# A change to a kernel

A Trainium2 kernel in Tile. Each change is traced through the code before it is run; then its result is given, and at the end why.

## The inputs

From the reference program:

~~~python
D_MODEL = 1024
BATCH = 1
SEQ = 256
DEPTH = 2
N_MIXERS = 2
ATTN_HEADS = 16
ATTN_HEAD_DIM = D_MODEL // ATTN_HEADS
ROT_DIM = ATTN_HEAD_DIM // 4
ROPE_THETA = 500000.0
MOBA_BLOCK = 256
MOBA_TOPK = 3
Q_CHUNK = 64
MLSTM_HEADS = 8
MLSTM_QK_DIM = D_MODEL // (2 * MLSTM_HEADS)
MLSTM_V_DIM = D_MODEL // MLSTM_HEADS
MLSTM_CHUNK = 64
GATE_SOFTCAP = 15.0
MLSTM_IN_WIDTH = 2 * MLSTM_HEADS * MLSTM_QK_DIM + MLSTM_HEADS * MLSTM_V_DIM + D_MODEL + 2 * MLSTM_HEADS
D_FF = ((8 * D_MODEL + 3 * 256 - 1) // (3 * 256)) * 256
RMS_EPS = 1e-6
kernel_name = "hybrid_moba_mlstm_swiglu"
_drawn_inputs = setup_inputs
def setup_inputs(seed: int = 0) -> dict:
    key = jax.random.key(seed)
    ks = jax.random.split(key, 16)
    n_attn = (DEPTH + 1) // 2
    n_mlstm = DEPTH // 2
    out_scale = (2 * DEPTH) ** -0.5
    def dense(k, shape, fan_in, scale=1.0):
        return jax.random.normal(k, shape, jnp.float32) * (scale * fan_in ** -0.5)
    def gain(k, shape):
        return 1.0 + 0.02 * jax.random.normal(k, shape, jnp.float32)
    x = jax.random.normal(ks[0], (BATCH, SEQ, D_MODEL), jnp.float32)
    attn_norm = gain(ks[1], (n_attn, D_MODEL))
    attn_w_qkv = dense(ks[2], (n_attn, D_MODEL, 3 * D_MODEL), D_MODEL)
    attn_w_o = dense(ks[3], (n_attn, D_MODEL, D_MODEL), D_MODEL, out_scale)
    mlstm_norm = gain(ks[4], (n_mlstm, D_MODEL))
    mlstm_w_in = dense(ks[5], (n_mlstm, D_MODEL, MLSTM_IN_WIDTH), D_MODEL)
    i_bias = 0.1 * jax.random.normal(ks[6], (n_mlstm, MLSTM_HEADS), jnp.float32)
    f_bias = (jnp.linspace(3.0, 6.0, MLSTM_HEADS, dtype=jnp.float32)[None, :]
              + 0.1 * jax.random.normal(ks[7], (n_mlstm, MLSTM_HEADS), jnp.float32))
    mlstm_b_gates = jnp.concatenate([i_bias, f_bias], axis=-1)
    mlstm_head_norm = gain(ks[8], (n_mlstm, D_MODEL))
    mlstm_w_out = dense(ks[9], (n_mlstm, D_MODEL, D_MODEL), D_MODEL, out_scale)
    ffn_norm = gain(ks[10], (DEPTH, D_MODEL))
    ffn_w_gate_up = dense(ks[11], (DEPTH, D_MODEL, 2 * D_FF), D_MODEL)
    ffn_w_down = dense(ks[12], (DEPTH, D_FF, D_MODEL), D_FF, out_scale)
    final_norm = gain(ks[13], (D_MODEL,))
    return {"x": x, "attn_norm": attn_norm, "attn_w_qkv": attn_w_qkv, "attn_w_o": attn_w_o,
            "mlstm_norm": mlstm_norm, "mlstm_w_in": mlstm_w_in, "mlstm_b_gates": mlstm_b_gates,
            "mlstm_head_norm": mlstm_head_norm, "mlstm_w_out": mlstm_w_out,
            "ffn_norm": ffn_norm, "ffn_w_gate_up": ffn_w_gate_up, "ffn_w_down": ffn_w_down,
            "final_norm": final_norm}
def setup_inputs(seed=0):
    import zlib
    import numpy as np
    out = dict(_drawn_inputs(seed))
    spreads = {}
    factors = {'attn_norm': 8.0,
     'mlstm_norm': 4.339,
     'mlstm_head_norm': 8.0,
     'ffn_norm': 4.773,
     'final_norm': 2.739}
    for name, (base, spread) in spreads.items():
        noise = np.random.default_rng([zlib.crc32(name.encode()), seed]).standard_normal(out[name].shape)
        drawn = base * np.exp(spread * noise) if base else spread * noise
        out[name] = __import__('jax').numpy.asarray(drawn.astype(out[name].dtype))
    for name, factor in factors.items():
        out[name] = (out[name] * factor).astype(out[name].dtype)
    return out
~~~

## The kernel

This version passes the check below. Parts that the changes do not touch are left out, as marked.

~~~python
# ... lines 1 to 4 stand in the diff
from concourse import mybir
from concourse._compat import with_exitstack
F32 = mybir.dt.float32
F32R = mybir.dt.float32r
BF16 = mybir.dt.bfloat16
AF = mybir.ActivationFunctionType
ALU = mybir.AluOpType
PSUM = bass.MemoryType.PSUM
P = 128
S = 256
NF = 8
# ... lines 16 to 29 stand in the diff
    def outer(name):
        return [(name + "*", k, 0) for k in range(NF)]
    def ffn(l):
        n = outer(f"gu{l}")
        nd = 0
        for j in range(4, NJ):
            while nd <= j - LAG and j >= 6:
                n.append((f"d{l}", nd // 2, nd % 2))
                nd += 1
            n += each(f"gu{l}", [j])
        return n + [(f"d{l}", i // 2, i % 2) for i in range(nd, NJ)]
    n = outer("aqk") + each("av", (0, 1)) + each("aqk", (4, 5, 6)) + each("av", (2,)) + each("aqk", (7,))
    n += each("av", (3,)) + each("ao", range(4)) + ffn(0)
    n += outer("mqk") + each("mv", (0, 1)) + each("mo", (0, 1)) + each("mv", (2, 3)) + each("mo", (2, 3))
# ... lines 44 to 56 stand in the diff
    acc_pool = ctx.enter_context(tc.tile_pool(name="acc", bufs=4, space=PSUM))
    ctx.enter_context(tc.manual_schedule(engines={mybir.EngineType.PE}))
    def ps_tile():
        return ps_pool.tile([P, 512], F32, name="ps", tag="ps")
    def acc_tile():
        return acc_pool.tile([P, 512], F32, name="acc", tag="acc")
    warm = const.tile([P, S], BF16, name="warm")
    nc.gpsimd.memset(warm, 0.0)
    wps = acc_tile()
    for _ in range(WARM):
# ... lines 67 to 89 stand in the diff
        for c in range(len(split), min(upto, len(names))):
# ... lines 91 to 97 stand in the diff
                    n0.feed(c)
            split[c] = (wh, wl)
    def unit(name, i, h, look=LOOK):
        c = index[(name, i, h)]
        prefetch(c + 1 + look)
        return split[c]
# ... lines 104 to 106 left out
    ident = tab_t[:, C_ID:C_ID + P]
    meancol = const.tile([P, 1], F32, name="meancol")
    nc.gpsimd.memset(meancol, 1.0 / 1024.0)
    mhalf = const.tile([P, 2], F32, name="mhalf")
    nc.gpsimd.memset(mhalf, -0.5)
    def mm(o, lhsT, rhs, start, stop):
        nc.tensor.matmul(o, lhsT=lhsT, rhs=rhs, start=start, stop=stop, skip_group_check=True)
    def mm3(o, a, b, start, stop):
        mm(o, a[0], b[0], start, False)
        mm(o, a[0], b[1], False, False)
        mm(o, a[1], b[0], False, stop)
    class Norm:
        def __init__(self, col):
            self.col = col
            self.h = xp.tile([P, NF, S], F32R, name="xh", tag="xh")
            self.l = xp.tile([P, NF, S], F32R, name="xl", tag="xl")
            self.ssum = None
            self.order = ExitStack()
        def feed(self, f):
            wc = vt[:, self.col + f:self.col + f + 1]
            nc.scalar.activation(self.h[:, f], X[:, f], AF.Copy, scale=wc)
            nc.vector.scalar_tensor_tensor(out=self.l[:, f], in0=X[:, f], scalar=wc,
                                           in1=self.h[:, f].bitcast(F32), op0=ALU.mult, op1=ALU.subtract)
        def square(self, f):
            if self.ssum is None:
                self.ssum = sm.tile([P, S], F32, name="ssum", tag="ssum", bufs=1)
                nc.gpsimd.tensor_mul(self.ssum, X[:, f], X[:, f])
            else:
                sq = sm.tile([P, S], F32, name="sq", tag="sq")
                nc.gpsimd.tensor_mul(sq, X[:, f], X[:, f])
                nc.gpsimd.tensor_add(self.ssum, self.ssum, sq)
        def mean(self):
            ms = acc_tile()
# ... lines 140 to 144 left out
        def rows(self):
            pb = acc_tile()
            for t in range(2):
                nc.tensor.transpose(pb[:, t * P:(t + 1) * P], self.r[:, t:t + 1].to_broadcast([P, P]), ident)
            self.R = sm.tile([P, S], F32, name="R", tag="R")
            nc.scalar.copy(self.R, pb[:, 0:S])
        def R2(self):
            return self.R.unsqueeze(1).to_broadcast([P, 2, S])
        def x(self, f):
            return (self.h[:, f], self.l[:, f])
        def xt(self, f, t):
            return (self.h[:, f, t * P:(t + 1) * P], self.l[:, f, t * P:(t + 1) * P])
    def pair_block(name, i, n, bank):
        for k in range(NF):
            if k % 4 == 0:
                u = unit(name, i, k // 4)
            for g in range(2):
                o = (k % 4) * S + g * P
                mm3(bank[:, g * S:(g + 1) * S], (u[0][:, o:o + P], u[1][:, o:o + P]), n.x(k),
                    k == 0 and g == 0, k == NF - 1)
            yield
    def first_block(name, n):
        banks = [ps_tile() for _ in range(4)]
        for k in range(NF):
            u = unit(name + "*", k, 0)
            for i in range(4):
                for g in range(2):
                    o = i * S + g * P
                    mm3(banks[i][:, g * S:(g + 1) * S], (u[0][:, o:o + P], u[1][:, o:o + P]), n.x(k),
# ... lines 174 to 185 stand in the diff
                u = unit(name, i0 + k // 4, k // 2 % 2)
            for t in range(2):
# ... lines 188 to 214 stand in the diff
        for f in fs:
            o = f * P
            mm3(acc[f // 2][:, (f % 2) * S:(f % 2 + 1) * S], (u[0][:, o:o + P], u[1][:, o:o + P]), rhs,
                first and f % 2 == 0, last)
    def out_steps(acc, name, i, src):
        for b in range(4):
            if i == 0:
                acc.append(acc_tile())
            if b == 0:
                u, rhs = unit(name, i // 2, i % 2), src.pop(i)
            out_tiles(acc, u, rhs, i == 0, False, fs=(2 * b, 2 * b + 1))
            yield
    def residual(acc, b):
# ... lines 228 to 293 stand in the diff
    nc.gpsimd.tensor_copy(idb, ident)
    triu = tab_t[:, C_TRIU:C_TRIU + P]
    tris = tab_t[:, C_TRIS:C_TRIS + P]
    sel = const.tile([P, 8], F32R, name="sel")
    nc.gpsimd.tensor_copy(sel, tab_t[:, C_ID2:C_ID2 + 8])
    AR = const.tile([P, 384], F32R, name="AR")
    nc.gpsimd.memset(AR.bitcast(F32), 0.0)
    def stacks(pool, mv, bufs, ubufs=2):
        u = pool.tile([P, 1024], F32R, name="u", tag="u", bufs=ubufs)
        nc.scalar.copy(u[:, 0:512], mv)
        nc.vector.tensor_sub(u[:, 512:1024], mv, u[:, 0:512].bitcast(F32))
        st = pool.tile([P, 2, 768], F32R, name="stk", tag="stk", bufs=bufs)
        for hh in range(2):
            r = slice(hh * 64, hh * 64 + 64)
            nc.sync.dma_start(out=st[0:64, hh].bitcast(F32), in_=u[r, 0:768].bitcast(F32))
            nc.sync.dma_start(out=st[64:128, hh, 0:512].bitcast(F32), in_=u[r, 512:1024].bitcast(F32))
            nc.sync.dma_start(out=st[64:128, hh, 512:768].bitcast(F32), in_=u[r, 0:256].bitcast(F32))
        return st
    def dots(o, T, a0, na, m0, nm):
        a = T[:, 256 + a0:256 + a0 + na]
        mm(o, a, T[:, m0:m0 + nm], True, False)
        mm(o, a, T[:, 512 + m0:512 + m0 + nm], False, True)
    with ExitStack() as actx:
        ap = actx.enter_context(tc.tile_pool(name="attn", bufs=3))
        ap1 = actx.enter_context(tc.tile_pool(name="attn1", bufs=1))
# ... lines 319 to 322 left out
        VT = ap1.tile([P, 2, 16, P], F32R, name="VT")
        swap = [8 + i if i < 8 else i - 8 if i < 16 else i for i in range(32)]
        st = {}
        def rotary(hp, bank):
            b3 = bank.rearrange("p (g t) -> p g t", g=2)
# ... lines 328 to 365 stand in the diff
            pt = pr.pop(h)
# ... lines 367 to 372 stand in the diff
            nc.vector.tensor_sub(pl, tp[:, 0:384], ph.bitcast(F32))
            pT[h] = (ph, pl)
        ot = {}
        pair = {}
        def values(h):
            hp, hh = h // 2, h % 2
            if hh == 0:
                pair[hp] = ps_tile()
            po = pair[hp]
            c = hh * S
            a = pT.pop(h)
            mm(po[:, c:c + S], VT[:, 0, h], a[0][:, 0:S], True, False)
            mm(po[:, c:c + S], VT[:, 0, h], a[1][:, 0:S], False, False)
            mm(po[:, c + P:c + S], VT[:, 1, h], a[0][:, S:384], False, False)
# ... lines 387 to 392 stand in the diff
                nc.scalar.copy(o[r, :], po[q, hh * S:(hh + 1) * S])
                nc.vector.tensor_add(o[r, :], po[r, hh * S:(hh + 1) * S], o[r, :])
            oh = ap.tile([P, S], F32R, name="oh", tag="oh", bufs=4)
            ol = ap.tile([P, S], F32R, name="ol", tag="ol", bufs=4)
            nc.scalar.copy(oh, o)
            nc.vector.tensor_sub(ol, o, oh.bitcast(F32))
            ot[hp] = (oh, ol)
# ... lines 400 to 423 stand in the diff
                                 n.R2())
            s = fp.tile([P, S], F32, name="sil", tag="sil", bufs=2)
            nc.scalar.activation(s, t[:, 0:S], AF.Silu)
            hd = fp.tile([P, S], F32, name="hd", tag="hd", bufs=2)
            nc.vector.tensor_mul(hd, s, t[:, S:512])
            hh = fp.tile([P, S], F32R, name="hh", tag="hh", bufs=7)
            hl = fp.tile([P, S], F32R, name="hl", tag="hl", bufs=7)
            nc.scalar.copy(hh, hd)
            nc.vector.tensor_sub(hl, hd, hh.bitcast(F32))
            hid[j] = (hh, hl)
        banks = first_block(f"gu{l}", n)
        for j in range(4):
# ... lines 436 to 444 stand in the diff
                down(nd)
                nd += 1
            b = ps_tile() if j > 4 else acc_tile()
# ... lines 448 to 458 stand in the diff
        mp = mctx.enter_context(tc.tile_pool(name="ml", bufs=2))
        m1 = mctx.enter_context(tc.tile_pool(name="ml1", bufs=1))
        VV = m1.tile([P, 2, 8, 258], F32R, name="VV")
        nc.gpsimd.memset(VV[:, :, :, 128:129].bitcast(F32), 1.0)
        nc.gpsimd.memset(VV[:, :, :, 257:258].bitcast(F32), 0.0)
        og = m1.tile([P, 2, 1024], F32, name="og")
        nc.scalar.activation(dummy, dummy, AF.Exp)
        banks = first_block("mqk", n)
        mst = {}
        for hp in range(4):
            qkt = m1.tile([P, 512], F32, name=f"mqk{hp}")
            nc.vector.tensor_mul(qkt.rearrange("p (g t) -> p g t", g=2),
                                 banks[hp].rearrange("p (g t) -> p g t", g=2), n.R2())
# ... lines 472 to 480 stand in the diff
                vh = VV[:, t, 4 * i:4 * i + 4, 0:P]
                vl = VV[:, t, 4 * i:4 * i + 4, 129:257]
                nc.scalar.activation(vh, src, AF.Copy, scale=n.r[:, t:t + 1])
                nc.vector.scalar_tensor_tensor(out=vl, in0=src, scalar=n.r[:, t:t + 1], in1=vh.bitcast(F32),
                                               op0=ALU.mult, op1=ALU.subtract)
        G = m1.tile([P, 2, 16], F32, name="G")
        logf = m1.tile([P, 2, 8], F32, name="logf")
        bias = m1.tile([P, 3, 8], F32, name="bias")
        em = m1.tile([P, 2, 8], F32, name="em")
# ... lines 490 to 499 stand in the diff
            e = m1.tile([P, 2, 8], F32, name="ge")
            nc.vector.scalar_tensor_tensor(out=e, in0=gf, scalar=-1.0, in1=gf, op0=ALU.mult, op1=ALU.max)
            nc.scalar.activation(e, e, AF.Exp, scale=-1.0)
            d = m1.tile([P, 2, 8], F32, name="gd")
            z = m1.tile([P, 2, 8], F32, name="gz")
            nc.vector.tensor_scalar(d, e, 2.0, None, op0=ALU.add)
            nc.vector.reciprocal(d, d)
            nc.vector.tensor_mul(z, e, d)
            z2 = m1.tile([P, 2, 8], F32, name="gz2")
            nc.vector.tensor_mul(z2, z, z)
            p = m1.tile([P, 2, 8], F32, name="gpoly")
            nc.gpsimd.tensor_scalar(p, z2, 2.0 / 15.0, 2.0 / 13.0, op0=ALU.mult, op1=ALU.add)
            for c in (11, 9, 7, 5, 3, 1):
                nc.gpsimd.tensor_mul(p, p, z2)
                nc.gpsimd.tensor_scalar(p, p, 2.0 / c, None, op0=ALU.add)
            nc.gpsimd.tensor_mul(p, p, z)
            nc.vector.scalar_tensor_tensor(out=logf, in0=gf, scalar=0.0, in1=p, op0=ALU.min, op1=ALU.subtract)
        zrow = m1.tile([8, S], F32, name="zrow")
        nc.gpsimd.memset(zrow, 0.0)
        mrow = m1.tile([8, S], F32, name="mrow")
        frow = m1.tile([8, S], F32, name="frow")
        def gates_2():
            fp = ps_tile()
            mm(fp[:, 0:16], triu, logf.rearrange("p a b -> p (a b)"), True, True)
# ... lines 524 to 530 left out
            rows = m1.tile([8, 512], F32, name="rows", tag="rows")
            nc.scalar.copy(rows, rp[0:8, :])
            nc.vector.tensor_tensor_scan(mrow, rows[:, 0:S], rows[:, S:512], 0.0, ALU.add, ALU.max)
            for t in range(2):
                sl = slice(t * P, (t + 1) * P)
# ... lines 536 to 541 left out
        def gates_3():
# ... lines 543 to 547 left out
        def heads_e(h):
            ep = ps_tile()
            mm(ep[:, 0:384], sel[:, h:h + 1].to_broadcast([P, P]), AR, True, False)
            mm(ep[:, 0:S], idb, emask, False, True)
            E = mp.tile([P, 384], F32, name="E", tag="E", bufs=2)
            for i, b in enumerate((1, 0, 2)):
                nc.scalar.activation(E[:, i * P:(i + 1) * P], ep[:, i * P:(i + 1) * P], AF.Exp,
                                     bias=bias[:, b, h:h + 1])
            pmat[h] = E
        def heads_a(h):
            E = pmat[h]
            T = mst[h // 2][:, h % 2]
            sp = ps_tile()
            dots(sp[:, P:384], T, 0, P, 0, S)
            dots(sp[:, 0:P], T, P, P, P, P)
            nc.vector.scalar_tensor_tensor(out=E, in0=sp[:, 0:384], scalar=0.125, in1=E, op0=ALU.mult, op1=ALU.mult)
            ph = mp.tile([P, 384], F32R, name="mph", tag="mph", bufs=3)
            pl = mp.tile([P, 384], F32R, name="mpl", tag="mpl", bufs=3)
            nc.scalar.copy(ph, E)
            nc.vector.tensor_sub(pl, E, ph.bitcast(F32))
            pmat[h] = (ph, pl)
        ym = {}
        hpre = {}
        def heads_b(h, t):
            if t == 0:
                hpre[h] = (mp.tile([P, 2, 129], F32, name="hpre", tag="hpre", bufs=2),
                           sm.tile([P, 8], F32, name="hsc", tag="hsc", bufs=3))
            ph, pl = pmat[h]
            hp_, sc = hpre[h]
            sq = mp.tile([P, P], F32, name="hsq", tag="hsq", bufs=1)
            ssq, d2, rs = sc[:, 0:2], sc[:, 2:4], sc[:, 4:6]
            blocks = ((P, 0),) if t == 0 else ((S, 0), (0, 1))
            nb = ps_tile()
            for i, (o, s) in enumerate(blocks):
                mm(nb[:, 0:258], ph[:, o:o + P], VV[:, s, h], i == 0, False)
                mm(nb[:, 0:258], pl[:, o:o + P], VV[:, s, h], False, i == len(blocks) - 1)
            nc.scalar.copy(hp_[:, t], nb[:, 128:257])
            nc.vector.tensor_add(hp_[:, t, 1:129], nb[:, 0:P], hp_[:, t, 1:129])
            nc.scalar.activation(sq, hp_[:, t, 1:129], AF.Square, scale=128.0 ** -0.5, accum_out=ssq[:, t:t + 1])
            if t == 0:
                return
            nc.vector.tensor_mul(d2, hp_[:, :, 0], hp_[:, :, 0])
            nc.vector.tensor_tensor(out=d2, in0=d2, in1=em[:, :, h], op=ALU.max)
            nc.vector.scalar_tensor_tensor(out=rs, in0=d2, scalar=EPS, in1=ssq, op0=ALU.mult, op1=ALU.add)
            nc.gpsimd.tensor_tensor(out=rs, in0=rs, in1=mhalf, op=ALU.pow)
            y = mp.tile([P, 2, P], F32, name="y", tag="y", bufs=3)
            for t in range(2):
                nc.vector.scalar_tensor_tensor(out=y[:, t], in0=hp_[:, t, 1:129], scalar=rs[:, t:t + 1],
                                               in1=og[:, t, h * P:(h + 1) * P], op0=ALU.mult, op1=ALU.mult)
            ym[h] = y
        yt = {}
        def heads_c(h):
            y = ym.pop(h)
            tp = ps_tile()
            for t in range(2):
                nc.tensor.transpose(tp[:, t * P:(t + 1) * P], y[:, t], ident)
            yh = mp.tile([P, S], F32R, name="yh", tag="yh", bufs=5)
            yl = mp.tile([P, S], F32R, name="yl", tag="yl", bufs=5)
            hn = vt[:, V_HEAD + h:V_HEAD + h + 1]
            nc.scalar.activation(yh, tp[:, 0:S], AF.Copy, scale=hn)
            nc.vector.scalar_tensor_tensor(out=yl, in0=tp[:, 0:S], scalar=hn, in1=yh.bitcast(F32), op0=ALU.mult,
                                           op1=ALU.subtract)
            yt[h] = (yh, yl)
        def o_evict(i, banks):
            rh = sm.tile([P, 2], F32, name="rh", tag="rh")
            nc.vector.tensor_scalar(rh, n.r, 0.5, None, op0=ALU.mult)
            for t in range(2):
                o = og[:, t, i * 512:(i + 1) * 512]
# ... lines 616 to 638 stand in the diff
def _tables():
    import numpy as np
    t = np.zeros((P, C_END), np.float32)
    pos = np.arange(S, dtype=np.float32)
    inv = np.float32(500000.0) ** (-np.arange(0, 16, 2, dtype=np.float32) / np.float32(16))
    ang = pos[:, None] * inv.astype(np.float32)[None, :]
    cos, sin = np.cos(ang).T, np.sin(ang).T
# ... lines 646 to 651 left out
    i, j = np.arange(P)[:, None], np.arange(P)[None, :]
    t[:, C_AMASK + P:C_AMASK + S] = np.where(j <= i, 0.0, -1e30)
    t[:, C_ID:C_ID + P] = np.eye(P)
    t[:, C_EMASK:C_EMASK + S] = np.tile(np.where(i <= j, 0.0, -30000.0), (1, 2))
# ... lines 656 to 661 left out
def _chunks(d):
# ... lines 663 to 671 left out
    def rows(a, i, h):
# ... lines 673 to 679 left out
    for n, i, h in unit_names():
        if n.endswith("*"):
            a, ca, cb = pairs[n[:-1]]
            c = np.stack([a[i * P:(i + 1) * P, c0:c0 + 512].reshape(P, 4, P) for c0 in (ca, cb)], axis=2)
            c = c.reshape(P, 1024)
        elif n in pairs:
            a, ca, cb = pairs[n]
            c = pair(a, ca + i * P, cb + i * P, h)
        elif n == "av":
            c = wide(wq, 2048, i, h)
        elif n == "ao":
            c = rows(wo, i, h)
        elif n == "mv":
            c = wide(wi, 1024, i, h)
        elif n == "mo":
            c = wide(wi, 2048, i, h)
        elif n == "mout":
            c = rows(wu, i, h)
        else:
            c = rows(d["ffn_w_down"][int(n[1])], i, h)
        out.append(c)
    return np.stack(out)
def kernel(**inputs):
    import numpy as np
    import concourse.bacc as bacc
    from concourse.bass_utils import run_bass_kernel_spmd
    d = {k: np.asarray(v) for k, v in inputs.items()}
    def col(v):
# ... lines 708 to 729 stand in the diff
~~~

## The check

Each version is built for the chip and then run in the instruction-level simulator with its race detector on. The run must end, and the outputs must be finite and agree with the reference within bounds. A version can fail by a data race, a semaphore race, a deadlock, NaN or inf, wrong values, a read of memory that it has not written, or a refusal by the build. The simulator fills memory that was never written with NaN and refuses most reads of bytes that still belong to an earlier tile. Tile gives a tile its slot at its first write; tiles of one tag take their slots in the order in which the code first writes them, while other ready work may be reordered; a deadlock over slots is found when the kernel is built.

## Change 1, to the kernel above

~~~diff
--- before.py
+++ after.py
@@ -1,4 +1,5 @@
 from contextlib import ExitStack
+from heapq import heappop, heappush
 from itertools import islice
 import concourse.bass as bass
 import concourse.tile as tile
@@ -16,14 +17,18 @@
 NJ = 22
 EPS = 1e-6
 LOOK = 4
+WBUFS = 8
 RAW = 4
 LAG = 5
-WARM = 20
-A_START, A_STEP, A_T, A_V, A_V8 = 24, 3.0, 7, 11, 66
+WARM = 16
+P_POOL = ()
+A_D1, A_D2, A_D3, A_D4, A_D5, A_D6, A_R, A_S = 1, 4, 1, 1, 1, 1, 2, 5
+MAN = {mybir.EngineType.DVE, mybir.EngineType.Activation}
+A_START, A_STEP, A_T, A_V, A_V8 = 26, 3.0, 9, 16, 66
 M_START, M_STEP, M_A, M_B, M_C, M_G2, M_G3 = 32, 5.0, 2, 8, 18, 22, 26
 C_COS, C_SIN, C_AMASK, C_ID = 0, 256, 512, 768
 C_EMASK, C_TRIU, C_TRIS, C_ID2, C_END = 896, 1152, 1280, 1408, 1416
-V_ATTN, V_FFN0, V_MLSTM, V_FFN1, V_FINAL, V_HEAD, V_BIAS, V_END = 0, 8, 16, 24, 32, 40, 48, 64
+V_ATTN, V_FFN0, V_MLSTM, V_FFN1, V_HEAD, V_BIAS, V_END = 0, 8, 16, 24, 32, 40, 56
 def unit_names():
     def each(name, ids):
         return [(name, i, h) for i in ids for h in range(2)]
@@ -44,13 +49,13 @@
     n += each("mout", range(4)) + ffn(1)
     return n
 @with_exitstack
-def trunk_kernel(ctx: ExitStack, tc: tile.TileContext, x, w, wg, vec, tab, out):
+def trunk_kernel(ctx: ExitStack, tc: tile.TileContext, x, w, wg, fw, tab, out):
     nc = tc.nc
     names = unit_names()
     index = {n: i for i, n in enumerate(names)}
     const = ctx.enter_context(tc.tile_pool(name="const", bufs=1))
     raw_pool = ctx.enter_context(tc.tile_pool(name="raw", bufs=RAW))
-    w_pool = ctx.enter_context(tc.tile_pool(name="wsplit", bufs=8))
+    w_pool = ctx.enter_context(tc.tile_pool(name="wsplit", bufs=WBUFS))
     xp = ctx.enter_context(tc.tile_pool(name="xp", bufs=1))
     sm = ctx.enter_context(tc.tile_pool(name="small", bufs=2))
     ps_pool = ctx.enter_context(tc.tile_pool(name="ps", bufs=4, space=PSUM))
@@ -67,23 +72,25 @@
         nc.tensor.matmul(wps[:, 0:S], lhsT=warm[:, 0:P], rhs=warm, start=True, stop=True)
     dummy = const.tile([P, 1], F32, name="dummy")
     nc.scalar.activation(dummy, warm[:, 0:1], AF.Exp)
-    X = xp.tile([P, NF, S], F32, name="X")
-    vt = const.tile([P, V_END], F32, name="vt")
+    XV = xp.tile([P, V_END + NF * S], F32, name="XV")
+    vt = XV[:, 0:V_END]
+    X = XV[:, V_END:].rearrange("p (f t) -> p f t", f=NF)
     tab_t = const.tile([P, C_END], F32, name="tab_t")
     raws = []
     split = {}
+    def pieces(c):
+        return (slice(0, S), slice(S, 1024)) if c == 0 else (slice(0, 1024),)
     def load(upto):
         while len(raws) < min(upto, len(names)):
             c = len(raws)
             raw = raw_pool.tile([P, 1024], F32, name="raw", tag="raw")
-            o = 0
-            if c == 0:
-                nc.sync.dma_start(out=raw[:, 0:S], in_=w[c][:, 0:S])
-                o = S
             if c < NF:
-                nc.sync.dma_start(out=X[:, c], in_=x[:, c])
-            nc.sync.dma_start(out=raw[:, o:], in_=w[c][:, o:])
-            if c == 3:
+                o = V_END + c * S
+                o = slice(o if c else 0, o + S)
+                nc.sync.dma_start(out=XV[:, o], in_=x[:, o])
+            for sl in pieces(c):
+                nc.sync.dma_start(out=raw[:, sl], in_=w[c][:, sl])
+            if c == 5:
                 nc.sync.dma_start(out=tab_t, in_=tab)
             raws.append(raw)
     def prefetch(upto):
@@ -91,7 +98,8 @@
             load(c + RAW - 1)
             wh = w_pool.tile([P, 1024], F32R, name="wh", tag="wh")
             wl = w_pool.tile([P, 1024], F32R, name="wl", tag="wl")
-            for sl in (slice(0, S), slice(S, 1024)) if c == 0 else (slice(0, 1024),):
+            cuts = (0, S, 512, 1024) if c == 0 else (0, 512, 1024) if c == 1 else (0, 1024)
+            for sl in map(slice, cuts, cuts[1:]):
                 nc.scalar.copy(wh[:, sl], raws[c][:, sl])
                 nc.vector.tensor_sub(wl[:, sl], raws[c][:, sl], wh[:, sl].bitcast(F32))
                 if c < NF and sl.start == 0:
@@ -174,12 +182,12 @@
                         k == 0 and g == 0, k == NF - 1)
             if k == 0:
                 n.order.close()
-            if k == 5:
+            if k == (5 if n is n0 else 4):
                 n.mean()
             if k == 6:
                 n.rows()
         return banks
-    def tok_block(name, i0, n, evict):
+    def tok_block(name, i0, n, evict, later):
         banks = [acc_tile() for _ in range(2)]
         for k in range(NF):
             if k % 2 == 0:
@@ -188,27 +196,38 @@
                 wh, wl = (a[:, (k % 2) * 512:(k % 2 + 1) * 512] for a in u)
                 mm3(banks[t], n.xt(k, t), (wh, wl), k == 0, k == NF - 1)
                 yield
-        evict(i0 // 2, banks)
+        later(evict, i0 // 2, banks)
     class Stream:
         def __init__(self, *gens):
             self.gens = list(gens)
-        def fill(self, steps):
-            while steps > 0 and self.gens:
+            self.pos = 0
+            self.queue = []
+            self.count = 0
+        def at(self, pos, f, *args):
+            heappush(self.queue, (pos, self.count, f, args))
+            self.count += 1
+        def later(self, d, f, *args):
+            self.at(self.pos + d, f, *args)
+        def step(self):
+            while self.gens:
                 ready, gen = self.gens[0]
                 if not ready():
-                    return
+                    return False
                 self.gens[0] = (always, gen)
-                if next(gen, self) is self:
-                    self.gens.pop(0)
-                else:
-                    steps -= 1
-        def run(self, events):
-            done = 0
-            for at, f in sorted(events, key=lambda e: e[0]):
-                self.fill(at - done)
-                done = max(done, at)
-                f()
-            self.fill(1000)
+                if next(gen, self) is not self:
+                    self.pos += 1
+                    return True
+                self.gens.pop(0)
+            return False
+        def run(self):
+            while self.queue:
+                if self.pos < self.queue[0][0] and self.step():
+                    continue
+                pos, _, f, args = heappop(self.queue)
+                self.pos = max(self.pos, pos)
+                f(*args)
+            while self.step():
+                pass
     def always():
         return True
     def out_tiles(acc, u, rhs, first, last, fs=range(NF)):
@@ -228,66 +247,56 @@
         xs = X[:, 2 * b:2 * b + 2].rearrange("p f t -> p (f t)")
         nc.vector.tensor_add(xs, xs, acc[b])
     def finish(acc, steps, col):
-        n = Norm(col) if col is not None else None
-        if n is not None:
-            n.order.enter_context(
-                tc.manual_schedule(engines={mybir.EngineType.DVE, mybir.EngineType.Activation}))
+        n = Norm(col)
+        n.order.enter_context(tc.manual_schedule(engines={mybir.EngineType.DVE, mybir.EngineType.Activation}))
         for b in range(4):
             for i, (u, rhs) in enumerate(steps):
                 out_tiles(acc, u, rhs, False, i == len(steps) - 1, fs=(2 * b, 2 * b + 1))
             residual(acc, b)
-            if n is None:
-                final_part(b)
-            elif b > 0:
+            if b > 0:
                 n.feed(2 * b - 2)
                 n.feed(2 * b - 1)
-        if n is not None:
-            n.feed(6)
-            n.feed(7)
-            for f in range(NF):
-                n.square(f)
+        n.feed(6)
+        n.feed(7)
+        for f in range(NF):
+            n.square(f)
         return n
-    fin = {}
-    def final_part(b):
-        xs = X[:, 2 * b:2 * b + 2].rearrange("p f t -> p (f t)")
-        if b in (0, 3):
-            fin[b] = sm.tile([P, 512], F32, name="fss", tag=f"fss{b}", bufs=1)
-            nc.scalar.activation(fin[b], xs, AF.Square)
-        else:
-            sq = sm.tile([P, 512], F32, name="fsq", tag="fsq", bufs=1)
-            nc.scalar.activation(sq, xs, AF.Square)
-            nc.vector.tensor_add(fin[0], fin[0], sq)
-        if b < 3:
-            return
-        ms = ps_tile()
-        for i, p in enumerate((0, 3)):
-            for t in range(2):
-                for g in range(2):
-                    mm(ms[:, t:t + 1], fin[p][:, g * S + t * P:g * S + (t + 1) * P], meancol,
-                       i == 0 and t == 0 and g == 0, i == 1 and g == 1)
-        r = sm.tile([P, 2], F32, name="r", tag="r")
-        nc.vector.tensor_scalar(r, ms[:, 0:2], EPS, None, op0=ALU.add)
-        nc.gpsimd.tensor_tensor(out=r, in0=r, in1=mhalf, op=ALU.pow)
-        pb = ps_tile()
+    def tok_tiles(acc, u, h, t, c, last):
+        sl, cs = slice(t * P, (t + 1) * P), slice(c * 512, (c + 1) * 512)
+        mm3(acc[2 * t + c], (h[0][:, sl], h[1][:, sl]), (u[0][:, cs], u[1][:, cs]), False, last)
+    def finish_last(acc, steps, fwb, fp):
         for t in range(2):
-            nc.tensor.transpose(pb[:, t * P:(t + 1) * P], r[:, t:t + 1].to_broadcast([P, P]), ident)
-        for f in range(NF):
-            nc.vector.scalar_tensor_tensor(out=X[:, f], in0=X[:, f], scalar=vt[:, V_FINAL + f:V_FINAL + f + 1],
-                                           in1=pb[:, 0:S], op0=ALU.mult, op1=ALU.mult)
-            if f % 2:
-                nc.sync.dma_start(out=out[:, f - 1:f + 1], in_=X[:, f - 1:f + 1])
+            ss = sm.tile([P, 4], F32, name="ss", tag="fss")
+            y = fp.tile([P, 1024], F32, name="yout", tag="yout")
+            for c in range(2):
+                cs = slice(c * 512, (c + 1) * 512)
+                for i, (u, h) in enumerate(steps):
+                    tok_tiles(acc, u, h, t, c, i == len(steps) - 1)
+                sq = fp.tile([P, 512], F32, name="fsq", tag="fsq")
+                nc.scalar.activation(sq, acc[2 * t + c], AF.Square, scale=1.0 / 32.0, accum_out=ss[:, c:c + 1])
+                if c == 0:
+                    nc.vector.tensor_mul(y[:, cs], acc[2 * t], fwb[:, cs])
+            nc.vector.scalar_tensor_tensor(out=ss[:, 2:3], in0=ss[:, 0:1], scalar=EPS, in1=ss[:, 1:2],
+                                           op0=ALU.add, op1=ALU.add)
+            nc.gpsimd.tensor_tensor(out=ss[:, 3:4], in0=ss[:, 2:3], in1=mhalf[:, 0:1], op=ALU.pow)
+            for c in range(2):
+                cs = slice(c * 512, (c + 1) * 512)
+                if c == 0:
+                    nc.scalar.activation(y[:, cs], y[:, cs], AF.Copy, scale=ss[:, 3:4])
+                else:
+                    nc.vector.scalar_tensor_tensor(out=y[:, cs], in0=acc[2 * t + 1], scalar=ss[:, 3:4],
+                                                   in1=fwb[:, cs], op0=ALU.mult, op1=ALU.mult)
+                nc.sync.dma_start(out=out[t * P:(t + 1) * P, cs], in_=y[:, cs])
     n = n0 = Norm(V_ATTN)
-    nc.sync.dma_start(out=vt, in_=vec)
     prefetch(NF - 1)
     for f in range(NF):
         n.square(f)
     banks = first_block("aqk", n)
     gw = const.tile([P, NF, 16], F32, name="gw")
     nc.sync.dma_start(out=gw, in_=wg)
-    gwh = const.tile([P, NF, 16], F32R, name="gwh")
-    gwl = const.tile([P, NF, 16], F32R, name="gwl")
-    nc.scalar.copy(gwh, gw)
-    nc.vector.tensor_sub(gwl, gw, gwh.bitcast(F32))
+    gws = const.tile([P, NF, 32], F32R, name="gws")
+    nc.scalar.copy(gws[:, :, 0:16], gw)
+    nc.vector.tensor_sub(gws[:, :, 16:32], gw, gws[:, :, 0:16].bitcast(F32))
     emask = const.tile([P, S], BF16, name="emask")
     nc.gpsimd.tensor_copy(emask, tab_t[:, C_EMASK:C_EMASK + S])
     idb = const.tile([P, P], BF16, name="idb")
@@ -328,38 +337,47 @@
             qk = ap.tile([P, 512], F32, name="qk", tag="qk", bufs=2)
             sh = ap.tile([P, 512], F32, name="sh", tag="sh", bufs=2)
             qk3, sh3 = (a.rearrange("p (g t) -> p g t", g=2) for a in (qk, sh))
+            nc.vector.stream_shuffle(sh, bank, swap)
             nc.vector.tensor_mul(qk3, b3, Cr.unsqueeze(1).to_broadcast([P, 2, S]))
-            nc.vector.stream_shuffle(sh, bank, swap)
             nc.gpsimd.tensor_mul(sh3, sh3, Sr.unsqueeze(1).to_broadcast([P, 2, S]))
             nc.gpsimd.tensor_add(qk, qk, sh)
-            st[hp] = stacks(ap, qk, 3)
+            def stack():
+                st[hp] = stacks(ap, qk, 3)
+            main.later(A_S, stack)
         def v_evict(n0, banks):
             for t in range(2):
+                dst = VT[:, t, n0 * 8:n0 * 8 + 8].rearrange("p (h two) d -> p h (two d)", two=2)
+                hi = dst.rearrange("p h (c d) -> p h c d", d=64)[:, :, 0::3]
                 src = banks[t].rearrange("p (h two d) -> p h two d", two=2, d=64)
-                dst = VT[:, t, n0 * 8:n0 * 8 + 8].rearrange("p (h two) d -> p h two d", two=2)
+                nc.scalar.activation(hi, src, AF.Copy, scale=n.r[:, t:t + 1])
                 for o in range(2):
-                    hs, ls = slice(o * 64, o * 64 + 64), slice(64 - o * 64, 128 - o * 64)
-                    nc.scalar.activation(dst[:, :, o, hs], src[:, :, o], AF.Copy, scale=n.r[:, t:t + 1])
-                    nc.vector.scalar_tensor_tensor(out=dst[:, :, o, ls], in0=src[:, :, o], scalar=n.r[:, t:t + 1],
-                                                   in1=dst[:, :, o, hs].bitcast(F32), op0=ALU.mult,
-                                                   op1=ALU.subtract)
+                    nc.vector.scalar_tensor_tensor(out=dst[:, :, 64 + o * 64:128 + o * 64], in0=src[:, :, o],
+                                                   scalar=n.r[:, t:t + 1], in1=hi[:, :, o].bitcast(F32),
+                                                   op0=ALU.mult, op1=ALU.subtract)
         pr = {}
         def scores(h):
             T = st[h // 2][:, h % 2]
             sc = ps_tile()
             dots(sc[:, 0:P], T, 0, P, 0, P)
             dots(sc[:, P:384], T, P, P, 0, S)
+            main.later(A_D1, softmax, h, sc)
+        def softmax(h, sc):
             mx = sm.tile([P, 2], F32, name="mx", tag="mx", bufs=3)
             ss = sm.tile([P, 2], F32, name="ss", tag="ss", bufs=3)
-            pt = ap.tile([P, 384], F32, name="p", tag="p", bufs=4)
-            for t, sl, ms in ((0, slice(0, P), slice(P, S)), (1, slice(P, 384), slice(0, S))):
+            pt = ap.tile([P, 384], F32, name="p", tag="p", bufs=5)
+            for t, sl, ms in ((1, slice(P, 384), slice(0, S)), (0, slice(0, P), slice(P, S))):
                 nc.vector.tensor_tensor_reduce(out=pt[:, sl], in0=sc[:, sl], in1=amask[:, ms], scale=-0.125,
                                                scalar=3.0e38, op0=ALU.add, op1=ALU.min, accum_out=mx[:, t:t + 1])
                 nc.scalar.activation(pt[:, sl], pt[:, sl], AF.Exp, bias=mx[:, t:t + 1], scale=-1.0,
                                      accum_out=ss[:, t:t + 1])
+            main.later(A_D2, normalize, h, pt, ss)
+        def normalize(h, pt, ss):
             nc.vector.reciprocal(ss, ss)
             for t, sl in ((0, slice(0, P)), (1, slice(P, 384))):
-                nc.gpsimd.tensor_scalar(pt[:, sl], pt[:, sl], ss[:, t:t + 1], None, op0=ALU.mult)
+                if t in P_POOL:
+                    nc.gpsimd.tensor_scalar(pt[:, sl], pt[:, sl], ss[:, t:t + 1], None, op0=ALU.mult)
+                else:
+                    nc.scalar.activation(pt[:, sl], pt[:, sl], AF.Copy, scale=ss[:, t:t + 1])
             pr[h] = pt
         pT = {}
         def transposes(h):
@@ -367,6 +385,8 @@
             tp = ps_tile()
             for i in range(3):
                 nc.tensor.transpose(tp[:, i * P:(i + 1) * P], pt[:, i * P:(i + 1) * P], ident)
+            main.later(A_D3, halves, h, tp)
+        def halves(h, tp):
             ph = ap.tile([P, 384], F32R, name="ph", tag="ph", bufs=3)
             pl = ap.tile([P, 384], F32R, name="pl", tag="pl", bufs=3)
             nc.scalar.copy(ph, tp[:, 0:384])
@@ -387,6 +407,8 @@
             mm(po[:, c + P:c + S], VT[:, 1, h], a[1][:, S:384], False, True)
             if hh == 0:
                 return
+            main.later(A_D4, heads_out, hp, po)
+        def heads_out(hp, po):
             o = ap.tile([P, S], F32, name="o", tag="o", bufs=2)
             for hh in range(2):
                 r, q = slice(hh * 64, hh * 64 + 64), slice(64 - hh * 64, 128 - hh * 64)
@@ -400,24 +422,28 @@
         def qk(hp):
             b = ps_tile()
             yield from pair_block("aqk", hp, n, b)
-            rotary(hp, b)
-        for hp in range(4):
-            rotary(hp, banks[hp])
+            main.later(A_D5, rotary, hp, b)
         acc = []
-        v1 = tok_block("av", 2, n, v_evict)
-        main = Stream((always, tok_block("av", 0, n, v_evict)), *[(always, qk(hp)) for hp in (4, 5, 6)],
+        v1 = tok_block("av", 2, n, v_evict, lambda *a: main.later(A_D6, *a))
+        main = Stream((always, tok_block("av", 0, n, v_evict, lambda *a: main.later(A_D6, *a))), *[(always, qk(hp)) for hp in (4, 5, 6)],
                       (always, islice(v1, 8)), (always, qk(7)), (always, v1),
                       *[((lambda hp=hp: hp in ot), out_steps(acc, "ao", hp, ot)) for hp in range(7)])
-        ev = []
+        for hp in range(4):
+            main.at(A_R * hp, rotary, hp, banks[hp])
         for h in range(16):
             s0 = A_START + A_STEP * h
-            ev.append((s0, lambda h=h: scores(h)))
-            ev.append((s0 + A_T, lambda h=h: transposes(h)))
-            ev.append((max(s0 + A_V, A_V8 if h >= 8 else 0), lambda h=h: values(h)))
-        main.run(ev)
+            main.at(s0, scores, h)
+            main.at(s0 + A_T, transposes, h)
+            main.at(max(s0 + A_V, A_V8 if h >= 8 else 0), values, h)
+        with tc.manual_schedule(engines=MAN):
+            main.run()
         n = finish(acc, [(unit("ao", 3, 1), ot.pop(7))], V_FFN0)
     def ffn(l, n, fp, col):
         hid = {}
+        last_phase = col is None
+        if last_phase:
+            fwb = fp.tile([P, 1024], F32, name="fwb", bufs=1)
+            nc.sync.dma_start(out=fwb, in_=fw)
         def post(j, bank):
             t = fp.tile([P, 512], F32, name="tgu", tag="tgu", bufs=2)
             nc.vector.tensor_mul(t.rearrange("p (g t) -> p g t", g=2), bank.rearrange("p (g t) -> p g t", g=2),
@@ -436,9 +462,22 @@
             post(j, banks[j])
         acc = []
         def down(j):
+            u = unit(f"d{l}", j // 2, j % 2)
             if not acc:
                 acc.extend(acc_tile() for _ in range(4))
-            out_tiles(acc, unit(f"d{l}", j // 2, j % 2), hid.pop(j), j == 0, False)
+                if last_phase:
+                    for b in range(4):
+                        t, c = b // 2, b % 2
+                        for i in range(4):
+                            nc.tensor.matmul(acc[b][:, i * P:(i + 1) * P], lhsT=X[:, 4 * c + i, t * P:(t + 1) * P],
+                                             rhs=ident, start=i == 0, stop=False, is_transpose=True,
+                                             skip_group_check=True)
+            if last_phase:
+                for b in range(4):
+                    tok_tiles(acc, u, hid[j], b // 2, b % 2, False)
+                hid.pop(j)
+            else:
+                out_tiles(acc, u, hid.pop(j), j == 0, False)
         nd = 0
         for j in range(4, NJ):
             while nd <= j - LAG and j >= 6:
@@ -448,11 +487,14 @@
             for _ in pair_block(f"gu{l}", j, n, b):
                 pass
             post(j, b)
-        last = (NJ - 1,) if col is not None else (NJ - 2, NJ - 1)
+        last = (NJ - 2, NJ - 1) if last_phase else (NJ - 1,)
         while nd < last[0]:
             down(nd)
             nd += 1
-        return finish(acc, [(unit(f"d{l}", j // 2, j % 2), hid.pop(j)) for j in last], col)
+        steps = [(unit(f"d{l}", j // 2, j % 2), hid.pop(j)) for j in last]
+        if last_phase:
+            return finish_last(acc, steps, fwb, fp)
+        return finish(acc, steps, col)
     with tc.tile_pool(name="ffn0", bufs=2) as fp:
         n = ffn(0, n, fp, V_MLSTM)
     with ExitStack() as mctx:
@@ -472,9 +514,10 @@
             mst[hp] = qkt
         gp = acc_tile()
         for k in range(NF):
-            mm3(gp[0:16, 0:S], (gwh[:, k], gwl[:, k]), n.x(k), k == 0, k == NF - 1)
-        graw = m1.tile([16, S], F32, name="graw", tag="rows")
-        nc.scalar.copy(graw, gp[0:16, 0:S])
+            for i in range(2):
+                mm(gp[0:32, 0:S], gws[:, k], n.x(k)[i], k == 0 and i == 0, k == NF - 1 and i == 1)
+        graw = m1.tile([32, S], F32, name="graw", tag="rows")
+        nc.scalar.copy(graw, gp[0:32, 0:S])
         def v_evict2(i, banks):
             for t in range(2):
                 src = banks[t].rearrange("p (h d) -> p h d", d=P)
@@ -490,10 +533,13 @@
         def gates_1():
             tp = ps_tile()
             for t in range(2):
-                nc.tensor.transpose(tp[:, t * 16:(t + 1) * 16], graw[:, t * P:(t + 1) * P], ident[0:16, 0:16])
-            for t in range(2):
-                nc.vector.scalar_tensor_tensor(out=G[:, t], in0=tp[:, t * 16:(t + 1) * 16], scalar=n.r[:, t:t + 1],
+                nc.tensor.transpose(tp[:, t * 32:(t + 1) * 32], graw[:, t * P:(t + 1) * P], ident[0:32, 0:32])
+            for t in range(2):
+                g = tp[:, t * 32:(t + 1) * 32]
+                nc.vector.scalar_tensor_tensor(out=G[:, t], in0=g[:, 0:16], scalar=n.r[:, t:t + 1],
                                                in1=vt[:, V_BIAS:V_BIAS + 16], op0=ALU.mult, op1=ALU.add)
+                nc.vector.scalar_tensor_tensor(out=G[:, t], in0=g[:, 16:32], scalar=n.r[:, t:t + 1],
+                                               in1=G[:, t], op0=ALU.mult, op1=ALU.add)
             nc.scalar.activation(G, G, AF.Tanh, scale=1.0 / 15.0)
             nc.vector.tensor_scalar(G, G, 15.0, None, op0=ALU.mult)
             gf = G[:, :, 8:16]
@@ -616,23 +662,25 @@
                 nc.scalar.activation(o, banks[t], AF.Tanh, scale=rh[:, t:t + 1])
                 nc.vector.tensor_scalar(o, o, 0.5, 0.5, op0=ALU.mult, op1=ALU.add)
         acc = []
-        main = Stream((always, tok_block("mv", 0, n, v_evict2)), (always, tok_block("mo", 0, n, o_evict)),
-                      (always, tok_block("mv", 2, n, v_evict2)), (always, tok_block("mo", 2, n, o_evict)),
+        main = Stream((always, tok_block("mv", 0, n, v_evict2, lambda *a: main.later(0, *a))), (always, tok_block("mo", 0, n, o_evict, lambda *a: main.later(0, *a))),
+                      (always, tok_block("mv", 2, n, v_evict2, lambda *a: main.later(0, *a))), (always, tok_block("mo", 2, n, o_evict, lambda *a: main.later(0, *a))),
                       *[((lambda h=h: h in yt), out_steps(acc, "mout", h, yt)) for h in range(7)])
         def m_stacks(hp):
             mst[hp] = stacks(mp, mst[hp], 2, 1)
-        ev = [(2, gates_1), (M_G2, gates_2), (M_G3, gates_3)]
+        main.at(2, gates_1)
+        main.at(M_G2, gates_2)
+        main.at(M_G3, gates_3)
         for hp in range(4):
-            ev.append((M_START + M_STEP * 2 * hp - 10, lambda hp=hp: m_stacks(hp)))
+            main.at(M_START + M_STEP * 2 * hp - 10, m_stacks, hp)
         for h in range(8):
             s0 = M_START + M_STEP * h
-            ev.append((s0, lambda h=h: heads_e(h)))
-            ev.append((s0 + M_A, lambda h=h: heads_a(h)))
+            main.at(s0, heads_e, h)
+            main.at(s0 + M_A, heads_a, h)
             s1 = max(s0 + M_B, 65 if h >= 4 else 0)
-            ev.append((s1, lambda h=h: heads_b(h, 0)))
-            ev.append((s1 + 2, lambda h=h: heads_b(h, 1)))
-            ev.append((max(s0 + M_C, s1 + 6), lambda h=h: heads_c(h)))
-        main.run(ev)
+            main.at(s1, heads_b, h, 0)
+            main.at(s1 + 2, heads_b, h, 1)
+            main.at(max(s0 + M_C, s1 + 6), heads_c, h)
+        main.run()
         n = finish(acc, [(unit("mout", 3, 1), yt.pop(7))], V_FFN1)
     with tc.tile_pool(name="ffn1", bufs=2) as fp:
         ffn(1, n, fp, None)
@@ -708,22 +756,21 @@
         return v.reshape(8, P).T
     vec = np.concatenate(
         [col(d["attn_norm"][0]), col(d["ffn_norm"][0]), col(d["mlstm_norm"][0]), col(d["ffn_norm"][1]),
-         col(d["final_norm"]), col(d["mlstm_head_norm"][0]),
+         col(d["mlstm_head_norm"][0]),
          np.broadcast_to(d["mlstm_b_gates"][0][None, :], (P, 16))], axis=1)
     arrays = {
-        "x": d["x"][0].T.reshape(NF, P, S).transpose(1, 0, 2),
+        "x": np.concatenate([vec, d["x"][0].T.reshape(NF, P, S).transpose(1, 0, 2).reshape(P, NF * S)], axis=1),
         "w": _chunks(d),
         "wg": d["mlstm_w_in"][0][:, 3072:3088].reshape(NF, P, 16).transpose(1, 0, 2),
-        "vec": vec,
+        "fw": np.broadcast_to(d["final_norm"][None, :], (P, 1024)),
         "tab": _tables(),
     }
     arrays = {k: np.ascontiguousarray(v) for k, v in arrays.items()}
     nc = bacc.Bacc("TRN2", target_bir_lowering=False, num_devices=1)
     args = [nc.dram_tensor(k, v.shape, mybir.dt.from_np(v.dtype), kind="ExternalInput").ap()
             for k, v in arrays.items()]
-    args.append(nc.dram_tensor("out", (P, NF, S), F32, kind="ExternalOutput").ap())
+    args.append(nc.dram_tensor("out", (S, 1024), F32, kind="ExternalOutput").ap())
     with tile.TileContext(nc, schedule_with_timeline_sim=True) as tc:
         trunk_kernel(tc, *args)
     r = run_bass_kernel_spmd(nc, [arrays], core_ids=[0])
-    o = np.asarray(r.results[0]["out"])
-    return np.ascontiguousarray(o.transpose(1, 0, 2).reshape(1024, S).T).reshape(1, S, 1024)
+    return np.asarray(r.results[0]["out"]).reshape(1, S, 1024)
~~~

### Trace

**Step 1. The diff in order.**
- Constants: `A_START` 26, `A_T` 9, `A_V` 16, `WARM` 16. New are, among others, `A_D1..A_D6 = 1, 4, 1, 1, 1, 1`, `A_R = 2`, `A_S = 5` and `MAN` = DVE and Activation. `V_FINAL` is gone and `V_END` is 56.
- `X` and `vt` become views of one tile `XV`; the DMA pieces of `x` carry the vectors.
- `prefetch` cuts chunks 0 and 1 more finely. `first_block` calls `n.mean()` at k = 4 for later norms.
- `tok_block` hands its eviction to `later`. `Stream` becomes a heap of (pos, count, f, args).
- `finish` loses its last-layer case. `finish_last` and `tok_tiles` produce token-major output with `fss`, `yout`, `fsq` and `fwb`.
- `gwh` and `gwl` merge into `gws` [P, 8, 32].
- Attention: `rotary` defers `stacks`; `scores`, `transposes`, `values`, `qk` and the V eviction defer their second halves; tag `p` has 5 buffers; the run sits under `tc.manual_schedule(engines=MAN)`.
- The second FFN puts X transposes into `acc`. mLSTM events use the heap. The host packs `x`, `fw` and `out` anew.

**Step 2. Loads into `XV`.** For c = 0, o = 56 and the slice is 0:312, so `vt` arrives with feature block 0. For c = 1 it is 312:568; for c = 7 it is 1848:2104, the end of 56 + 2048. The host concatenates 5·8 + 16 = 56 vector columns first: attn, ffn0, mlstm, ffn1, head, bias. These match `V_HEAD` 40 and `V_BIAS` 48. `n0.feed(c)` reads `vt` after piece 0 wrote it. The constant table now loads at c = 5, and its readers get an ordinary tracked dependency.

**Step 3. `v_evict` layout.** `dst` is [P, 4, 256]; split into c × 64 and stepped 0::3 it gives columns 0–63 and 192–255. The low parts land at 64–127 for o = 0 and 128–191 for o = 1. The removed code put them in the same places: head 0 high then low, head 1 low then high.

**Step 4. Positions of the attention stream.** `step` raises `pos` once per yield. The first `tok_block` occupies positions 1 to 16, `qk(4)` 17 to 24, `qk(5)` 25 to 32, `qk(6)` 33 to 40, half of `v1` 41 to 48, `qk(7)` 49 to 56, and the other half 57 to 64. Scores for h fall at 26 + 3h, from 26 to 71. The stack for head pair 4 comes at 25 + 5 = 30, before scores(8) at 50; the one for pair 7 comes at 62, before scores(14) at 68. No name is read before it is filled.

**Step 5. Tag `stk`, three slots.** Stacks 0 to 3 come at positions 5, 7, 9 and 11, while pair 0 is read until scores(1) at 29. Does the fourth block an engine in program order? The writers of `st` are `nc.sync.dma_start`, and SP is outside `MAN` and outside the PE schedule. PE, ACT and DVE can reach scores(1), after which the fourth DMA gets its slot. `u` has two slots: stack 4 at position 30 can take the slot of stack 2. This tag does not stop the run.

**Step 6. Tag `qk`, two slots.** The allocation is `qk = ap.tile([P, 512], F32, name="qk", tag="qk", bufs=2)`. Its first writer is now `nc.vector.tensor_mul(qk3, b3, ...)`, on DVE. Its last readers sit in `stacks`: `nc.scalar.copy(u[:, 0:512], mv)` on ACT and `nc.vector.tensor_sub(u[:, 512:1024], mv, ...)` on DVE. Formerly `rotary` ended with those reads. Now they are inside `stack`, queued by `main.later(A_S, stack)`, five positions on.

The heap by hand, beginning with `main.at(A_R * hp, rotary, hp, banks[hp])` at 0, 2, 4 and 6:
- pos 0: rotary(0) writes qk buffer 0 and queues stack(0) at 5.
- pos 2, after two `tok_block` steps: rotary(1) writes buffer 1 and queues stack(1) at 7.
- pos 4: the heap top is (4, rotary(2)), ahead of (5, stack(0)). rotary(2) issues `stream_shuffle` into `sh`, then `tensor_mul` into a third `qk` tile.
- pos 5: stack(0) issues the ACT copy and the DVE `tensor_sub` that end the life of the first `qk` tile.

At position 4 both slots are taken: tile 0 is held until stack(0), and tile 1 until stack(1) at 7.

**Step 7. Could the DVE reach stack(0) first?** Only if the scheduler may move the `tensor_sub` of position 5 ahead of the `tensor_mul` of position 4. The whole of `main.run()` is inside `with tc.manual_schedule(engines=MAN)`, and `MAN` contains `mybir.EngineType.DVE`, so DVE instructions keep the order in which the code issues them. The `tensor_mul` of rotary(2) waits for a `qk` slot; the slot needs the `tensor_sub` of stack(0); that stands behind the `tensor_mul` on the same in-order engine. The cycle closes with no DMA or PE instruction able to break it. In the earlier version each rotary's reads preceded the next rotary's write, so two slots were enough.

Tag `sh`, also with two slots, does not add to this: its last reader is the GpSimd `tensor_add` of the same rotary.

**Step 8. PSUM slots of `ps` in the stream.** The four `first_block` banks end with the rotaries at 0 to 6 if those run. Later `qk` banks, `sc`, `tp` and `po` share four slots. `sc` and `tp` live one position each, a `qk` bank nine, and a `po` from the even `values` to the odd one plus one, about four. Near position 42 the live set is one each of `sc`, `po` and perhaps `tp`, with the bank of `qk(6)` just freed at 41. No count above four appears there.

**Step 9. The last layer.** The transposes write acc[b] with `start=i == 0`. The Trainium skill says on PSUM that a start clears the written bits of the whole 2 KiB bank, and that a write without start overwrites where the bit is clear. Columns 128 to 511 are therefore overwritten, not added, and the fp32 transpose sets bits, so the down matmuls accumulate. `Square` with scale 1/32 gives x²/1024, and the two sums plus EPS feed the pow. `y` is acc·w·r in both halves. The values agree with the old formula.

**Step 10. Gates and space.** `gws` has 32 columns, so `gp[0:32]` holds both weight parts times h and l, added in `gates_1`; this adds one small term. The FFN pool grows by 16 KiB (`fwb` 4, `yout` 8, `fsq` 4) beside about 22 KiB of its own and roughly 120 KiB of standing pools, well under 208 KiB. The attention pool gains 1536 bytes for `p`, while `small` loses 6 KiB.

**Step 11. Weighing.** The arithmetic and layouts close. The slot cycle on `qk` does not depend on timing: three rotaries stand on the in-order DVE before the first stack, with two buffers. The forecast is a deadlock found while the kernel is built, at the third rotary.

Verdict before the run: it deadlocks (chance of passing: 5 in 100).

### Result

The version deadlocked.

~~~text
DeadlockException: Deadlock detected!
Tile raw_591 (needed by I-592, InstDMACopy from kernel.py::92) is waiting for a slot of tag 'raw' (without tag= or offset=, a tile's tag is its name) of pool 'raw' (bufs=4); all of that tag's slots are held by raw_415, raw_479, raw_509, raw_553.
Tile qk_503 (needed by I-506, InstTensorTensor from kernel.py::341) is waiting for a slot of tag 'qk' (without tag= or offset=, a tile's tag is its name) of pool 'attn' (bufs=2); all of that tag's slots are held by qk_471, qk_491.
If the tiles on a line above must be live at the same time, raise bufs= for their tag or give some of them another tag.
  line 773, in kernel: with tile.TileContext(nc, schedule_with_timeline_sim=True) as tc:
~~~

## Trying a fix

Step 6 found this fault: qk_503 is the third rotary's tile, while qk_471 and qk_491 hold both slots for stacks queued by `main.later(A_S, stack)`. The raw_591 line is likely a consequence, its splits standing behind the blocked engine. A third buffer fits the peak and keeps the deferral.

~~~diff
--- before.py
+++ after.py
@@ -335,5 +335,5 @@
         def rotary(hp, bank):
             b3 = bank.rearrange("p (g t) -> p g t", g=2)
-            qk = ap.tile([P, 512], F32, name="qk", tag="qk", bufs=2)
+            qk = ap.tile([P, 512], F32, name="qk", tag="qk", bufs=3)
             sh = ap.tile([P, 512], F32, name="sh", tag="sh", bufs=2)
             qk3, sh3 = (a.rearrange("p (g t) -> p g t", g=2) for a in (qk, sh))
~~~

At position 4 three `qk` tiles are live; stack(0) at 5 precedes rotary(3) at 6, so three slots suffice. Later pairs hold one. The cost is 2 KiB per partition, less than the 6 KiB that `small` gave up even with 1.5 KiB more for `p`. The remaining risk is PSUM: at position 50 `sc`, `tp`, `po` and the bank of qk(7) fill exactly four `ps` slots, which still closes. Numerical faults in the untested last layer are possible. Chance of passing: 82 in 100.

The patched version passed the check.

The pass confirms that a third `qk` buffer lets the build finish and that the values agree in the simulator; the patched version was not run on a chip. The patch cures the fault for the check. It keeps `A_R`, `A_S`, the deferred stacks and `MAN`, adds no order, and gives up 2 KiB per partition. The `raw` wait went with it, as the try held likely.

## Why change 1 failed

A tile's slot comes free only after its last reads, where these are its last use. Where those reads and the write that waits for the slot share an engine kept in code order, the reads must be issued first. The rule follows from the code and the slot message.

Before the change, `rotary` called `stacks` itself, and `main.run(ev)` ran without a manual DVE order, so two slots were enough.

On a chip. The build stops while the instructions are being ordered, so no program exists and nothing reaches a chip.

The trace in hindsight. Steps 6 and 7 decided it, and they hold: the heap order and the ordered DVE leave the third `qk` write without a slot.

Step 5 is false for the failing version in "PE, ACT and DVE can reach scores(1)": DVE stops at rotary(2), position 4, while scores(1) is at 29. Step 7 in effect corrects it. The trace did not foresee the `raw` wait.

Step 2 is false in "These match `V_HEAD` 40 and `V_BIAS` 48". Those are the old values. The diff sets `V_HEAD` to 32 and `V_BIAS` to 40, and these match the host's order, in which four vectors of 8 columns come before the head norm. The conclusion that the layouts agree stands.

The patched version differs only in the buffer count of `qk`, so its pass supports the closures on `XV`, `v_evict`, PSUM slots, the last layer, gates and space in the simulator. No second fault showed.

To carry over. When a tile's last reads are deferred to a later queue position on an engine kept in code order that also makes the first writes of its tag, count how many new first writes of that tag are issued before those reads; the count of live tiles must stay within `bufs`.
